# A change to a kernel

A Trainium2 kernel in raw Bass. Each change is traced through the code before it is run; then its result is given, and at the end why.

## The inputs

From the reference program:

~~~python
D_MODEL = 1024
BATCH = 1
SEQ = 1024
DEPTH = 1
DEC_BATCH = 8
DEC_SEQ = 8
PAST_LEN = 8192
PAGE_SIZE = 128
RET_HEADS = 8
RET_DK = 64
RET_DV = D_MODEL // RET_HEADS
RET_CHUNK = 128
ROPE_BASE = 10000.0
LRU_WIDTH = D_MODEL
LRU_BLOCKS = 16
LRU_BW = LRU_WIDTH // LRU_BLOCKS
CONV_W = 4
LRU_C = 8.0
PEER_HEADS = 8
PEER_NKEYS = 128
PEER_N = PEER_NKEYS * PEER_NKEYS
PEER_DKEY = 256
PEER_HALF = PEER_DKEY // 2
PEER_TOPK = 16
PEER_BLOCK = 128
Q_W = RET_HEADS * RET_DK
V_W = RET_HEADS * RET_DV
IN_WIDTH = 2 * Q_W + 2 * V_W + 2 * LRU_WIDTH + 2 * D_MODEL
EPS = 1e-6
kernel_name = "hybrid_retention_rglru_peer_adaln_step"
F32 = jnp.float32
_drawn_inputs = setup_inputs
def setup_inputs(seed: int = 0) -> dict:
    key = jax.random.key(seed)
    ks = jax.random.split(key, 32)
    nrm = lambda k, shape, s: jax.random.normal(k, shape, F32) * s
    gain = lambda k, shape: 1.0 + 0.05 * jax.random.normal(k, shape, F32)
    a0 = jax.random.uniform(ks[17], (DEPTH, LRU_WIDTH), F32, minval=0.9, maxval=0.999)
    return {
        "x_prompt": nrm(ks[0], (BATCH, SEQ, D_MODEL), 1.0),
        "x_sample": nrm(ks[1], (DEC_BATCH, DEC_SEQ, D_MODEL), 1.0),
        "c_prompt": nrm(ks[2], (BATCH, D_MODEL), 1.0),
        "c_sample": nrm(ks[3], (DEC_BATCH, D_MODEL), 1.0),
        "state_ret": nrm(ks[4], (DEPTH, DEC_BATCH, RET_HEADS, RET_DK, RET_DV), 0.5),
        "state_lru": nrm(ks[5], (DEPTH, DEC_BATCH, LRU_WIDTH), 0.5),
        "state_conv": nrm(ks[6], (DEPTH, DEC_BATCH, CONV_W - 1, LRU_WIDTH), 1.0),
        "w_ada": nrm(ks[7], (DEPTH, D_MODEL, 6 * D_MODEL), 0.5 * D_MODEL ** -0.5),
        "b_ada": nrm(ks[8], (DEPTH, 6 * D_MODEL), 0.01),
        "norm1_w": gain(ks[9], (DEPTH, D_MODEL)),
        "w_in": nrm(ks[10], (DEPTH, D_MODEL, IN_WIDTH), D_MODEL ** -0.5),
        "ret_gn_w": gain(ks[11], (DEPTH, V_W)),
        "conv_w": nrm(ks[12], (DEPTH, CONV_W, LRU_WIDTH), CONV_W ** -0.5),
        "conv_b": nrm(ks[13], (DEPTH, LRU_WIDTH), 0.01),
        "lru_wa": nrm(ks[14], (DEPTH, LRU_BLOCKS, LRU_BW, LRU_BW), LRU_BW ** -0.5),
        "lru_ba": nrm(ks[15], (DEPTH, LRU_WIDTH), 0.01),
        "lru_wx": nrm(ks[16], (DEPTH, LRU_BLOCKS, LRU_BW, LRU_BW), LRU_BW ** -0.5),
        "lru_bx": nrm(ks[18], (DEPTH, LRU_WIDTH), 0.01),
        "lru_lambda": jnp.log(a0) - jnp.log1p(-a0),
        "w_out": nrm(ks[19], (DEPTH, D_MODEL, D_MODEL), D_MODEL ** -0.5),
        "norm2_w": gain(ks[20], (DEPTH, D_MODEL)),
        "peer_wq": nrm(ks[21], (DEPTH, D_MODEL, PEER_HEADS * PEER_DKEY), D_MODEL ** -0.5),
        "peer_k1": nrm(ks[22], (DEPTH, PEER_NKEYS, PEER_HALF), PEER_HALF ** -0.5),
        "peer_k2": nrm(ks[23], (DEPTH, PEER_NKEYS, PEER_HALF), PEER_HALF ** -0.5),
        "peer_u": nrm(ks[24], (DEPTH, PEER_N, D_MODEL), D_MODEL ** -0.5),
        "peer_v": nrm(ks[25], (DEPTH, PEER_N, D_MODEL), 1.0),
        "final_norm_w": gain(ks[26], (D_MODEL,)),
    }
def setup_inputs(seed=0):
    import zlib
    import numpy as np
    out = dict(_drawn_inputs(seed))
    spreads = {}
    factors = {'ret_gn_w': 3.738, 'lru_ba': 24.815, 'lru_bx': 8.0}
    for name, (base, spread) in spreads.items():
        noise = np.random.default_rng([zlib.crc32(name.encode()), seed]).standard_normal(out[name].shape)
        drawn = base * np.exp(spread * noise) if base else spread * noise
        out[name] = __import__('jax').numpy.asarray(drawn.astype(out[name].dtype))
    for name, factor in factors.items():
        out[name] = (out[name] * factor).astype(out[name].dtype)
    return out
~~~

## The kernel

This version passes the check below. Parts that the changes do not touch are left out, as marked.

~~~python
import math
from contextlib import ExitStack
import numpy as np
import concourse.bass as bass
from concourse import mybir
F32 = mybir.dt.float32
U32 = mybir.dt.uint32
BF16 = mybir.dt.bfloat16
ALU = mybir.AluOpType
ACT = mybir.ActivationFunctionType
AX = mybir.AxisListType.X
P = 128
D = 1024
KC = D // P
SEQ = 1024
# ... lines 16 to 20 left out
H = 8
# ... lines 22 to 29 left out
NKEY = 128
# ... lines 31 to 33 left out
BANK = 512
STAIRS = ((0, 1, 16, 0), (1, 1, 8, 16), (2, 2, 5, 24), (4, 4, 3, 34), (8, 8, 1, 46))
NCAND = 54
ADA_W = 512
ADA_CH = ADA_W // P
NSLAB = 6 * D // ADA_W
EARLY = (2, 3, 0, 1)
# ... lines 41 to 44 left out
GT = 2 * P
NGRP = SEQ // GT
SG = 0
XG = ((0, GT + TS), (GT + TS, GT), (2 * GT + TS, GT), (3 * GT + TS, GT))
PW = 2 * NKEY
HK = NKEY // 2
VB, SB, VD = 4, 4, 6
QB = P // SB
EB = 4
NSU = H // 2
NUNIT = NGRP * H + NSU
# ... lines 56 to 58 left out
TKU = 17
NU = SEQ + TS
FIRST_Q, LAST_Q = -2, 4 * NGRP - 3
SLOTS = 14
ORDER = (0, 1, 8, 2, 3, 4, 5, 6, 7)
def stages():
# ... lines 65 to 69 left out
    for n, i in enumerate(range(FIRST_Q, LAST_Q + 1)):
        rows.append((i, cuts[n], cuts[n + 1], units[n], units[n + 1], QB))
    return rows
def steps(row):
    _, n0, n1, m0, m1, count = row
    pieces = (m1 - m0) * NPIECE
    for j in range(count):
        yield (range(m0 * NPIECE + pieces * j // count, m0 * NPIECE + pieces * (j + 1) // count),
               range(n0 + (n1 - n0) * j // count, n0 + (n1 - n0) * (j + 1) // count))
def placed():
    done, read = [], []
    for row in stages():
        for pieces, cols in steps(row):
            for x in pieces:
                if x % NPIECE == NPIECE - 1:
                    done.append(cols.start)
                if x % NPIECE == 9:
                    read.append(cols.start)
    return done, read
def tables():
# ... lines 90 to 112 left out
    c = {
# ... lines 114 to 118 left out
        "ident": np.eye(P),
# ... lines 120 to 127 left out
        self.nt = self.n // P
# ... lines 129 to 138 left out
class Chain:
    def __init__(self, eng, sem):
        self.eng, self.sem, self.base, self.k, self.off = eng, sem, 0, 0, None
    def __call__(self, ins):
        self.k += 1
        ins.then_inc(self.sem, 1)
        at = self.base + self.k
        self.eng.wait_ge(self.sem, at if self.off is None else self.off + at)
# ... lines 147 to 154 left out
def program(nc, I, O, S):
    ctx = ExitStack()
    def sem(name):
        return ctx.enter_context(nc.semaphore(name))
    def sb(c, name, shape, dt=F32):
        return c.enter_context(nc.sbuf_tensor(name, shape, dt))
    def bc(ap, axis, shape):
        return ap.unsqueeze(axis).broadcast_to(shape)
    def pslice(z, bank, n):
        return bank[:, n * BANK:n * BANK + z.slices[n][1] - z.slices[n][0]]
    def evac(z, out, bank, func, **kw):
        if z.sample:
            return nc.scalar.activation(out, bank[:, 0:TA], func, **kw)
        two = bank[:, :].rearrange("p (n c) -> p n c", c=BANK)[:, :, 0:CUT]
# ... lines 169 to 172 left out
    with ctx:
        vacc = ctx.enter_context(nc.psum_tensor("vacc", [P, KC, GT], F32))
        scat = [ctx.enter_context(nc.psum_tensor(f"scat{i}", [P, 512], F32)) for i in range(2)]
        tps = ctx.enter_context(nc.psum_tensor("tps", [P, 512], F32))
        nps = ctx.enter_context(nc.psum_tensor("nps", [P, 512], F32))
        vflat = vacc[:, :, :].rearrange("p k t -> p (k t)")
        pj, pk, R = vflat[:, 0:2 * BANK], vflat[:, 2 * BANK:4 * BANK], scat
        dve_chain, act_chain, pool_chain = sem("dve_chain"), sem("act_chain"), sem("pool_chain")
        dl_ = Chain(nc.vector, dve_chain)
# ... lines 182 to 201 left out
        ident = sb(ctx, "ident", [P, P])
# ... lines 203 to 209 left out
        scr = sb(ctx, "scr", [P, 2, 2 * PW])
# ... lines 211 to 218 left out
        oh2 = sb(ctx, "oh2", [P, 2, SB, NKEY], BF16)
        oh1 = sb(ctx, "oh1", [P, EB, SB // 2, HK, 2], BF16)
        oh1w = sb(ctx, "oh1w", [P, 2, 3, SB // 2, HK, 2], BF16)
        e1s, e2s = sb(ctx, "e1s", [P, GT], BF16), sb(ctx, "e2s", [P, GT])
        wpart = sb(ctx, "wpart", [P, GT // SB, 3, SB // 2, 2], BF16)
# ... lines 224 to 232 left out
        scr_, cand_, cid_ = (t[:, :, :].rearrange("p a b -> p (a b)") for t in (scr, cand, cid))
# ... lines 234 to 254 left out
        lruo = carve(e2s, 0, [P, KC, 1 + NB])
# ... lines 256 to 267 left out
        def w_in_load(sp, f, j):
            a, b = (0, CW) if j == 0 else (CW + (j - 1) * P, CW + j * P)
            dst = w_qkv if j == 0 else w_part[j - 1]
            src = I["w_in"][bass.ds(f, 1), :, a:b].rearrange("o (k p) n -> p (o k) n", p=P)
            sp.dma_start(dst[:, :, :], src).then_inc(w_in_sems[j], 16)
        def wab_load(sp, f):
            for q in range(2):
                src = I["wax"][bass.ds(f, 1), 64 * q:64 * q + 64].rearrange("o p a e -> p (o a) e")
                sp.dma_start(wab[64 * q:64 * q + 64, :, 64 * q:64 * q + 64], src).then_inc(wab_in, 16)
        def s0_load(sp, f):
            src = I["state_ret"][:, bass.ds(f, 1)].rearrange("b o k v -> k (b o) v")
            sp.dma_start(S0[:, :, :], src).then_inc(S0_in, 16)
        def slab_load(sp, f):
            src = I["w_ada"][:, bass.ds(f * ADA_W + len(EARLY) * ADA_W, ADA_W)].rearrange("(k p) n -> p k n", p=P)
            sp.dma_start(ada_late[:, :, :], src).then_inc(ada_in[0], 16)
# ... lines 283 to 295 left out
        with nc.Block() as block:
            @block.sync
            def _(sp):
# ... lines 299 to 301 left out
                for dst, src in ((cT, "cT"), (vec, "vec"), (bada, "bada"), (ident, "ident")):
                    sp.dma_start(dst[:], I[src]).then_inc(small_in, 16)
# ... lines 304 to 315 left out
                for dst, src in ((rope_c, "rope_c"), (rope_s, "rope_s"), (dmask, "dmask"), (smask, "smask"), (xi, "xi"),
                                 (zeta, "zeta"), (szeta, "szeta"), (gch, "gch"), (h0, "h0"), (c0, "c0"), (iota, "iota")):
                    sp.dma_start(dst[:], I[src]).then_inc(small_in, 16)
# ... lines 319 to 322 left out
            def _(act):
# ... lines 324 to 335 left out
                def copy_row(i):
# ... lines 337 to 340 left out
                    act.activation(row[u], R[u][0:1 + NB, 0:ADA_W], ACT.Copy).then_inc(row_ready, 1)
# ... lines 342 to 349 left out
                act.activation(rstdB[:, 0:CUT], nps[:, 0:CUT], ACT.Sqrt, bias=epsb[:, 0:1], scale=1.0 / D).then_inc(sd_ready, 1)
                act.activation(rstdB[:, CUT:LATER], tps[:, 0:CUT], ACT.Sqrt, bias=epsb[:, 0:1], scale=1.0 / D).then_inc(sd_ready, 1)
# ... lines 352 to 358 left out
            def _(pe):
                pe.wait_ge(ones_ready, 4)
                pe.wait_ge(act_done, 1)
                def sums(z, lo):
                    for k in range(KC):
                        pe.wait_ge(sq_ready, lo + k + 1)
                        for n, (a, b) in enumerate(z.slices):
                            dst = pslice(z, pj, n) if z.sample else (nps, tps)[n][:, 0:CUT]
# ... lines 367 to 378 left out
                def turn(i):
                    u = i % 2
                    pe.wait_ge(row_ready, i + 1)
                    if i >= 2:
                        pe.wait_ge(mod_read, i - 1)
                    hold(pe)
                    for m in range(ADA_CH):
                        mm = pe.transpose(pk[:, u * 512 + m * 9:u * 512 + (m + 1) * 9], row[u][:, m * P:(m + 1) * P], ident[0:1 + NB, 0:1 + NB])
                    mm.then_inc(row_turned, 1)
# ... lines 388 to 390 left out
                turn(0)
                turn(1)
# ... lines 393 to 395 left out
                turn(2)
                turn(3)
# ... lines 398 to 486 left out
        def mg_load(sp, g, heads):
            n = XG[g][1]
            src = S["mga"] if g == 0 else S["mgb"][:, :, (g - 1) * GT:g * GT]
            sp.dma_start(hn2T[g][:, 0:heads, 0:n], src[0:heads].rearrange("f p t -> p f t")).then_inc(mg_in[g % 2], 16)
# ... lines 491 to 502 left out
        def mixed_high(pe, z, g):
# ... lines 504 to 507 left out
            if g == SG:
                pe.wait_ge(var_free, z.base + H + 1)
                for m in range(KC):
                    for k in range(KC):
                        src = hn2T[g][:, k, GT:] if k < KC - 1 else z.osb[:, GT:]
                        mm = pe.matmul(scat[0][:, m * TS:(m + 1) * TS], wo[:, k, m * P:(m + 1) * P], src, start=(k == 0), stop=(k == KC - 1))
# ... lines 514 to 563 left out
        def tokens_high(act, z, f):
# ... lines 565 to 567 left out
            act.activation(z.tok[:, lo:hi, :], pk[:, 0:(hi - lo) * CW].rearrange("p (t c) -> p t c", c=CW), ACT.Copy).then_inc(pk_free, 1)
        def tokens_low(act, z, f):
# ... lines 570 to 572 left out
            act.activation(z.tok[:, lo:hi, :], pj[:, 0:(hi - lo) * CW].rearrange("p (t c) -> p t c", c=CW), ACT.Copy).then_inc(qkv_ready, 1)
            act.wait_ge(qkv_ready, f + (b + 1))
            act.sem_inc(pj_free, 1)
        def mix_scalar(act, z, f, last):
# ... lines 577 to 579 left out
            if z.sample:
                act.activation(z.xr[:, HIST:HIST + FIRST], pj[:, 0:FIRST], ACT.Copy)
                act.activation(z.xrs[:, :, 0:HIST], c0[:, fs, :].rearrange("p o (b j) -> p (o b) j", j=HIST), ACT.Copy)
                act.activation(z.xrs[:, :, HIST:], seqs(pj[:, FIRST:TA], NS), ACT.Copy).then_inc(xr_ready, 1)
            else:
                act.activation(z.xr[:, 0:HIST], convo[:, fs, 0:HIST].rearrange("p o j -> p (o j)"), ACT.Copy)
                evac(z, z.xr[:, HIST:], pj, ACT.Copy).then_inc(xr_ready, 1)
# ... lines 587 to 628 left out
            for n, (lo, hi) in enumerate(z.slices):
# ... lines 630 to 633 left out
        def qkv_tiles(pe, z, bank, tiles, free, ready):
            pe.wait_ge(*free)
            for t in range(*tiles):
                dst = bank[:, (t - tiles[0]) * CW:(t - tiles[0] + 1) * CW]
# ... lines 638 to 647 left out
        def mix_tensor(pe, z, f, last):
            b = z.base
            use = {"pj": 1, "pk": 1}
            def bank_wait(bank):
                n = 5 if bank == "pj" else 4
                pe.wait_ge(pj_free if bank == "pj" else pk_free, f * n + (n * b + use[bank] + 1))
                use[bank] += 1
            def part(j, bank, s):
                if s >= len(z.slices):
                    return
                if s == 0:
                    pe.wait_ge(w_in_sems[j], f * 16 + (16 * b + 16))
                    bank_wait(bank)
                lo, hi = z.slices[s]
                for k in range(KC):
                    mm = pe.matmul(pslice(z, pj if bank == "pj" else pk, s), w_part[j - 1][:, k, :], z.hnT[:, k, lo:hi], start=(k == 0), stop=(k == KC - 1))
                if s == len(z.slices) - 1:
                    ready, n = (pj_ready, 5) if bank == "pj" else (pk_ready, 4)
                    mm.then_inc(ready, 1)
                    pe.wait_ge(ready, f * n + (n * b + use[bank]))
                    pe.sem_inc(w_used[j], 1)
            def lru_gate(g):
                bank_wait("pj")
                for n, (lo, hi) in enumerate(z.slices):
# ... lines 672 to 682 left out
            def transposes(which, quad):
# ... lines 684 to 687 left out
                for n, (w, t) in enumerate([(which, t) for t in range(*quad)] if which < 2 else [(0, z.nt), (1, z.nt)]):
                    mm = pe.transpose(r[0:DK, n * P:(n + 1) * P], z.qkr[:, t, w, :], ident[:, :])
                mm.then_inc(st_ready, 1)
            def kv(quad):
                r = stage_wait()
                pe.wait_ge(kz_ready, f + (b + 1))
                for n, c in enumerate(range(*quad)):
                    mm = pe.matmul(r[0:DK, n * P:(n + 1) * P], z.kz[:, c, :], z.tok[:, c, P:2 * P], start=True, stop=True)
                mm.then_inc(st_ready, 1)
            def score(quad):
                r = stage_wait()
                pe.wait_ge(qkT_ready, f + (b + 1))
                for n, c in enumerate(range(*quad)):
# ... lines 701 to 721 left out
            def slab_turn():
# ... lines 723 to 725 left out
                for m in range(ADA_CH):
                    mm = pe.transpose(r[:, m * 9:(m + 1) * 9], z.row[:, m * P:(m + 1) * P], ident[0:1 + NB, 0:1 + NB])
                mm.then_inc(st_ready, 1)
            def outp(quad):
                r = stage_wait()
                pe.wait_ge(pT_ready, f + (b + 1))
                for n, c in enumerate(range(*quad)):
# ... lines 733 to 744 left out
            def mean(s, src, wait):
# ... lines 746 to 748 left out
                mm = pe.matmul(r[:, 0:hi - lo], onesm[:, :], src[:, lo:hi], start=True, stop=True)
# ... lines 750 to 806 left out
        def mix_vector(v, z, f, fill):
# ... lines 808 to 935 left out
            for i, (lo, hi) in enumerate(z.slices):
# ... lines 937 to 1026 left out
        sc0 = vbuf[:, :, :].rearrange("p s (h n) -> p (s h) n", n=2 * PW)
        scst = [carve(sqb_, u * 2 * PW, [P, 2 * PW]) for u in range(2)]
# ... lines 1029 to 1031 left out
        done, read = placed()
        wq_in = [sem(f"wq_in{i}") for i in range(4)]
        hn_out, sp_out, sc_in = [sem(f"hn_out{i}") for i in range(2)], [sem(f"sp_out{i}") for i in range(2)], [sem(f"sc_in{i}") for i in range(2)]
        x2_out = sem("x2_out")
        x2_ready, sq_ready2, ssum2, sd2, hn2_ready = (sem(n) for n in ("x2_ready", "sq_ready2", "ssum2", "sd2", "hn2_ready"))
        scaled2, q_ps, qh_ready, s_ps, s_ready, tr_ready, tr_free = (sem(n) for n in ("scaled2", "q_ps", "qh_ready", "s_ps", "s_ready", "tr_ready", "tr_free"))
        tk, dk, pos_ready, hot_ready, idx_ready, max_ready, exp_ready = (sem(n) for n in ("tk", "dk", "pos_ready", "hot_ready", "idx_ready", "max_ready", "exp_ready"))
        landed = [sem(f"landed{i}") for i in range(VD)]
        h_in, v_in = [sem("h_in0"), sem("h_in1")], [sem(f"v_in{i}") for i in range(VB)]
        used, v_used, gelu_ready, tr4_ready, picks_ready, oh_ready, sc_ps, w_evac, vacc_ready, ev_ready = (sem("s4_" + n) for n in (
            "used", "v_used", "gelu_ready", "tr4_ready", "picks_ready", "oh_ready", "sc_ps", "w_evac", "vacc_ready", "ev_ready"))
        x2g_in, sq4_ready, sums_ready, rs_ready, y_ready, y_out, ef_ready, acc_ready, oh2_ready, abs_ready, eq_ready = (sem("s4_" + n) for n in (
            "x2g_in", "sq4_ready", "sums_ready", "rs_ready", "y_ready", "y_out", "ef_ready", "acc_ready", "oh2_ready", "abs_ready", "eq_ready"))
        xs_in, trs_ready, xs_ready, sqs_ready, ns_ready, rss_ready, ys_ready = (sem("s4_" + n) for n in (
            "xs_in", "trs_ready", "xs_ready", "sqs_ready", "ns_ready", "rss_ready", "ys_ready"))
        def batch0(i):
            return (i - FIRST_Q) * QB
        def quarter_place(i):
            return i % 2, 1 if i >= 0 and i % 4 < 2 else 0
        def unit(m):
            if m < NGRP * H:
# ... lines 1053 to 1061 stand in the diff
            return 8 * g + (1 if g > SG else 0)
        def turn_bank(g, t):
            return vflat[:, 0:D] if g > 1 else vflat[:, t * D:(t + 1) * D]
        first_scat = [vflat[:, (2 + h) * BANK:(2 + h) * BANK + SB * HK] for h in range(2)]
        def turns(g, t):
            return 2 * g + t + (1 if g > SG else 0)
        HN_OUT = {2: 48, 3: 16, 4: 64, 5: 32, 6: 80, 7: 48, 8: 32}
        with nc.Block() as block:
            @block.sync
            def _(sp):
                def wq_load(j):
                    if j >= 4:
                        sp.wait_ge(q_ps, j - 3)
                    sp.dma_start(wq[j % 4][:, :, :].rearrange("p k n -> p (k n)"), I["wq"][j % (2 * H)]).then_inc(wq_in[j % 4], 16)
                def x2_store(g):
                    c0, n = XG[g]
                    sp.wait_ge(x2_ready, x2_end(g))
                    sp.dma_start(S["x2"][:, :, c0:c0 + n].rearrange("k p t -> p k t"), x2T[g][:, :, 0:n]).then_inc(x2_out, 16)
                def h_load(t):
                    sp.wait_ge(hn_out[t % 2], HN_OUT[t])
                    sp.wait_ge(used, (t - 1) * P)
                    sp.dma_start(htok[:, t % 2, :], S["hn2"][t]).then_inc(h_in[t % 2], 16)
                def v_stream(g, lo, hi):
# ... lines 1085 to 1135 left out
                sp.wait_ge(x2_out, 16 * NGRP)
                x3_load(0)
                sp.wait_ge(tk, (H - 1) * TKU + 10)
                cut, end = 5 * NKEY // VB // 8, NKEY // VB
                for g in range(NGRP):
                    if g < NGRP - 1:
                        h_load(2 * g + 3)
                    v_stream(g, 0, cut)
                    if g < NGRP - 1:
# ... lines 1145 to 1157 left out
                sp.wait_ge(ys_ready, 1)
                sp.dma_start(O["y"][:, :, SEQ:T].rearrange("k p t -> p k t"), xs).then_inc(xs_in, 16)
                y_store(NGRP - 1)
                sp.wait_ge(y_out, 16 * NGRP)
                sp.wait_ge(xs_in, 32)
            @block.gpsimd
            def _(g):
                def products(m, t):
                    g.wait_ge(pos_ready, m + 1)
                    g.tensor_tensor(hot[:, t, :, :], hot[:, t, :, :], bc(cid[:, t, :], 1, [P, TOPK, NCAND]), ALU.mult).then_inc(hot_ready, 1)
                def gather(n, table, t, col):
                    s = n % VD
                    if n >= VD:
                        g.wait_ge(used, n - VD + 1)
                    hold(g)
# ... lines 1173 to 1186 stand in the diff
                    return min(at, G * GT + h * TOPK - 1)
                for t in range(2):
                    products(0, t)
                for n in range(NU):
                    t = n // P
                    if n % TOPK == 0 and t % 2 == 0:
# ... lines 1193 to 1199 stand in the diff
                                products(m, x)
                for n in range(NU, NU + TS):
                    gather(n, I["peer_v"], NT - 1, n - NU)
            @block.vector
            def _(v):
                dl_(v.tensor_copy(iota4[:, :, :], bc(iota[:, :], 2, [P, NKEY, 2])))
                v.sem_inc(sc_ps, 2)
                def residual(g, between=None):
                    x = x2T[g]
                    v.wait_ge(x_in[g % 2], 16 * (g // 2 + 2))
                    for m in range(KC):
                        v.wait_ge(o2_ready, x2_begin(g) + 2 * (m // 2) + 2)
                        v.scalar_tensor_tensor(x[:, m, 0:GT], vacc[:, m, :], g1T[:, m, 0:1], x[:, m, 0:GT], ALU.mult, ALU.add).then_inc(x2_ready, 1)
                        if between is not None:
                            between()
# ... lines 1215 to 1239 left out
                def ids(m):
                    G, h, nt = unit(m)
                    v.wait_ge(hot_ready, 2 * m + 2 if m < NGRP * H else NGRP * H + m + 1)
# ... lines 1243 to 1245 left out
                def soft_low(G):
                    n = 2 * H if G < NGRP else NSU
# ... lines 1248 to 1250 left out
                def soft_high(G):
                    n = 2 * H if G < NGRP else NSU
                    gv = gw[:, G % 2, :, :, :].rearrange("p t h k -> p (t h) k")[:, 0:n, :]
                    v.wait_ge(exp_ready, G + 1)
                    dl_(v.tensor_reduce(gsum[:, 0:n], gv, AX, ALU.add))
                    dl_(v.reciprocal(gsum[:, 0:n], gsum[:, 0:n]))
                    dl_(v.tensor_tensor(gv, gv, bc(gsum[:, 0:n], 2, [P, n, TOPK]), ALU.mult))
                def piece(x):
                    m, p = divmod(x, NPIECE)
                    G, h, nt = unit(m)
                    at = m * TKU
                    src = sc0[:, h, :] if G == 0 else scr[:, m % 2, :]
                    src = src.rearrange("p (t u n) -> p t u n", u=2, n=NKEY)
                    vals, idxs = gw[:, G % 2, :, h, :], bp
                    if p < 10:
# ... lines 1266 to 1271 stand in the diff
                            ids(m - 1)
                        v.wait_ge(tk, at + p)
                        hold(v)
                        for t in range(nt):
                            a, ix, sr = tv[:, u, t, :], ti[:, u, t, :], src[:, t, u, :]
                            if r == 0:
                                ins = v.max(a[:, 0:8], sr)
                            elif r == 1:
                                ins = v.max_index(ix[:, 0:8], a[:, 0:8], sr)
                            elif r == 2:
                                ins = v.match_replace(sr, a[:, 0:8], sr, LOW)
                            elif r == 3:
                                ins = v.max(a[:, 8:16], sr)
                            else:
                                ins = v.max_index(ix[:, 8:16], a[:, 8:16], sr)
                        ins.then_inc(tk, 1)
                    elif p == 10:
                        v.wait_ge(tk, at + 10)
                        v.tensor_copy(tf[:, :, 0:nt, :], ti[:, :, 0:nt, :])
                        pairs(cand, tv[:, 0, :, :], tv[:, 1, :, :], nt).then_inc(tk, 1)
                    elif p == 11:
                        v.wait_ge(tk, at + 11)
# ... lines 1294 to 1296 left out
                        ins.then_inc(tk, 1)
                        v.wait_ge(tk, at + 12)
# ... lines 1299 to 1301 left out
                        ins.then_inc(tk, 1)
                    elif p == 12:
                        v.wait_ge(tk, at + 13)
# ... lines 1305 to 1307 left out
                        ins.then_inc(tk, 1)
                        v.wait_ge(tk, at + 14)
# ... lines 1310 to 1312 left out
                        ins.then_inc(tk, 1)
                    elif p == 13:
                        v.wait_ge(tk, at + 15)
# ... lines 1316 to 1318 left out
                        ins.then_inc(tk, 1)
                    elif p == 14:
                        v.wait_ge(tk, at + 16)
                        v.tensor_copy(bpf[:, 0:nt, :], bp[:, 0:nt, :])
                        pairs(cid, tf[:, 0, :, :], tf[:, 1, :, :], nt).then_inc(tk, 1)
                    else:
                        v.wait_ge(tk, at + 17)
                        shp = [P, nt, TOPK, NCAND]
                        v.tensor_tensor(hot[:, 0:nt, :, :], iota[:, 0:NCAND].unsqueeze(1).unsqueeze(1).broadcast_to(shp), bc(bpf[:, 0:nt, :], 3, shp), ALU.is_equal).then_inc(pos_ready, 1)
                        if m % H == H - 1 or m == NUNIT - 1:
                            soft_low(G)
                def dot(n):
# ... lines 1331 to 1333 left out
                    elif c == 0:
# ... lines 1335 to 1338 left out
                    s, c = n % VD, n - NU
                    if c == 0:
                        dl_(v.memset(acc[:, :], 0.0))
                    v.wait_ge(used, n)
                    v.wait_ge(landed[s], 16 * (n // VD + 1))
                    v.scalar_tensor_tensor(acc[:, :], rows[:, s, :], dots[(NT - 1) % 3][:, c:c + 1], acc[:, :], ALU.mult, ALU.add).then_inc(used, 1)
                def tile_weights(t, n):
                    w = gw[:, (t // 2) % 2, t % 2, :, :].rearrange("p h k -> p (h k)")
                    v.wait_ge(gelu_ready, t + 1)
                    return v.tensor_tensor(dots[t % 3][:, 0:n], dots[t % 3][:, 0:n], w[:, 0:n], ALU.mult)
                def picks_low(t):
                    u = t % 2
                    e = eidx[:, (t // 2) % 2, u, :]
                    n = [ef[:, w, :].bitcast(U32) for w in range(2)]
                    v.tensor_scalar(n[0], e, 7, None, ALU.logical_shift_right)
                    dl_(v.tensor_scalar(n[1], e, NKEY - 1, None, ALU.bitwise_and))
# ... lines 1355 to 1367 stand in the diff
                        ins = v.tensor_copy(part, d4)
                        if j < 2:
                            dl_(ins)
                            dl_(v.tensor_tensor(d4, d4, part, ALU.subtract))
                    ins.then_inc(picks_ready, 1)
                    v.wait_ge(picks_ready, t + 1)
                def tile_picks(t):
                    picks_low(t)
                    picks_high(t)
                def quarter(row):
                    i = row[0]
                    u, half = quarter_place(i)
                    for j, (pieces, cols) in enumerate(steps(row)):
                        b, h = batch0(i) + j, j % 2
                        if b == 6 * SB:
                            scale(3)
                        if j % EB == 0:
                            k = slice(u * P + j * SB, u * P + (j + EB) * SB)
                            shp = [P, EB * SB // 2, HK, 2]
                            if b:
                                v.wait_ge(oh_ready, b)
                            v.tensor_tensor(oh1[:, :, :, :, :].rearrange("p q a k n -> p (q a) k n"), bc(iota4[:, half * HK:(half + 1) * HK, :], 1, shp),
                                            bc(e1s[:, k].rearrange("p (a n) -> p a n", n=2), 2, shp), ALU.is_equal).then_inc(eq_ready, 1)
                            v.wait_ge(eq_ready, b // EB + 1)
                        v.wait_ge(sc_ps, b + 1)
                        shp = [P, 3, SB // 2, HK, 2]
# ... lines 1394 to 1414 left out
                def mixed_step(at):
                    for x in at[0]:
                        piece(x)
                    for n in at[1]:
                        dot(n)
                plan = stages()
# ... lines 1421 to 1423 left out
                for at in steps(plan[0]):
                    mixed_step(at)
                for at in steps(plan[1]):
                    mixed_step(at)
# ... lines 1428 to 1430 left out
                for u in range(2):
                    v.wait_ge(sp_out[u], 16 * (NSU // 2))
                v.memset(zB.la[:, 0:1], 0.0)
                for half in range(2):
                    if half:
                        ids(H - 1)
                    slots = steps(plan[2 + half])
                    for f in range(half * H // 2, (half + 1) * H // 2):
                        mix_vector(v, zB, f, lambda: mixed_step(next(slots)))
                residual(1)
                v.wait_ge(lo_out, 32)
                soft_high(0)
                picks_low(0)
                slots = steps(plan[4])
                residual(2, lambda: mixed_step(next(slots)))
                picks_high(0)
# ... lines 1447 to 1455 stand in the diff
                for row in plan[7:]:
                    i = row[0]
                    g, q = divmod(i, 4)
                    quarter(row)
                    if i >= 0 and q == 3:
                        finish(g)
                    if i == 10:
                        ids(NUNIT - 1)
                    if i == 11:
                        soft_high(NGRP)
                        tile_weights(NT - 1, TS).then_inc(ef_ready, 1)
                        v.wait_ge(ef_ready, NT)
                    if i == 12:
                        dl_(v.tensor_tensor(sel, ident[:, 0:TS], ident[:, TS:P], ALU.add))
                        v.wait_ge(used, NU + TS)
# ... lines 1471 to 1480 left out
                a4 = tps[:, :].rearrange("p (k b t) -> p k b t", k=KC, t=NS)
                dl_(v.tensor_tensor(ps.rearrange("p k (b t) -> p k b t", t=NS), a4, bc(g2T[:, :, 1:1 + NB], 3, [P, KC, NB, NS]), ALU.mult))
                v.tensor_tensor(xs, xs, ps, ALU.add).then_inc(xs_ready, 1)
                norm(NGRP - 2)
# ... lines 1485 to 1488 left out
                finish(NGRP - 1)
                norm(NGRP - 1)
            @block.scalar
            def _(act):
# ... lines 1493 to 1503 left out
                def root2(g):
                    act.wait_ge(ssum2, g + 1)
                    n = XG[g][1]
                    act.activation(rstd2[:, 0:n], nps[:, 0:n], ACT.Sqrt, bias=epsb[:, 0:1], scale=1.0 / D).then_inc(sd2, 1)
                def shift2(g):
                    for k in range(KC):
                        act.wait_ge(scaled2, x2_begin(g) + k + 1)
                        act.activation(hn2T[g][:, k, 0:GT], hn2T[g][:, k, 0:GT], ACT.Identity, bias=sh2T[:, k, 0:1]).then_inc(hn2_ready, 1)
                def query(g, h, u):
                    act.wait_ge(q_ps, 16 * g + 2 * h + u + 1)
                    if h or g:
                        act.wait_ge(s_ps, scored(8 * g + h - 1) + 1)
                    ins = act.activation(qh[u][:, :], scat[u][:, 0:GT], ACT.Copy)
                    if g == SG:
                        ins = act.activation(qs[:, u, h % NSU, h // NSU, :], scat[u][:, GT:GT + TS], ACT.Copy)
                    ins.then_inc(qh_ready, 1)
                def scores(m):
                    act.wait_ge(s_ps, scored(m) + 1)
                    G, h, nt = unit(m)
# ... lines 1523 to 1529 stand in the diff
                    act.activation(scst[at % 2][:, 0:n], tps[:, lo:lo + n], ACT.Copy).then_inc(s_ready, 1)
                    act.wait_ge(s_ready, scored(m) + 1)
                    act.dma_start(S["sc"][spilled(m)][:, 0:n], scst[at % 2][:, 0:n]).then_inc(sp_out[at % 2], 16)
                def turned(g, t):
                    act.wait_ge(tr_ready, turns(g, t) + 1)
                    if g == 0:
                        act.activation(htok[:, t, :], turn_bank(g, t), ACT.Copy).then_inc(tr_free, 1)
                        return
                    if HN_OUT[2 * g + t] > 16:
                        act.wait_ge(hn_out[t], HN_OUT[2 * g + t] - 16)
                    act.activation(stg[t][:, :], turn_bank(g, t), ACT.Copy).then_inc(tr_free, 1)
                    act.wait_ge(tr_free, turns(g, t) + 1)
                    act.dma_start(S["hn2"][2 * g + t], stg[t][:, :]).then_inc(hn_out[t], 16)
                def turned_sample():
                    act.wait_ge(tr_ready, 2 * SG + 3)
                    act.activation(stg[0][0:TS, :], vflat[0:TS, 0:D], ACT.Copy).then_inc(tr_free, 1)
# ... lines 1546 to 1548 left out
                def expo(G):
                    n = 2 * H if G < NGRP else NSU
# ... lines 1551 to 1556 left out
                def hot2(b0, u, i, q):
# ... lines 1558 to 1560 left out
                    for n in range(SB):
                        k = i * (VB * SB) + (u * P + q * SB + n)
                        ins = act.activation(oh2[:, h, n, :], iota[:, :], ACT.Abs, bias=e2s[:, bass.ds(k, 1)], scale=-1.0)
# ... lines 1564 to 1566 left out
                def evacuate(b0, u, half, i, q, banks=scat):
                    act.wait_ge(sc_ps, b0 + i * VB + (q + 3))
                    act.activation(W[:, half * HK:(half + 1) * HK, bass.ds(i * (VB * SB) + (u * P + q * SB), SB)],
                                   banks[q % 2][:, 0:SB * HK].rearrange("p (t e) -> p e t", t=SB), ACT.Copy).then_inc(w_evac, 1)
                def quarter(i, between=None):
# ... lines 1572 to 1575 left out
                    act.wait_ge(picks_ready, tile + 1)
# ... lines 1577 to 1596 left out
                def root(g):
                    act.wait_ge(sums_ready, 2 * g + 2)
                    act.activation(rs4[:, :], nps[:, 0:GT], ACT.Sqrt, bias=epsb[:, 0:1], scale=1.0 / D).then_inc(rs_ready, 1)
# ... lines 1600 to 1612 left out
                def later(x):
                    if x == 3:
                        squares2(3)
                    elif x == 11:
                        root2(2)
                    elif x == 14:
                        shift2(2)
                def first_hot2(b):
                    act.wait_ge(picks_ready, b // QB + 1)
                    hot2(0, 0, 0, b)
                def scattered(x):
                    if x == 10:
                        root2(3)
                    for b in (2 * x, 2 * x + 1):
                        evacuate(0, 0, 0, 0, b, first_scat)
# ... lines 1628 to 1636 left out
                for m in range(NGRP * H, NUNIT):
# ... lines 1638 to 1640 left out
                for u in range(2):
                    act.wait_ge(sp_out[u], 16 * (NSU // 2))
                tokens_high(act, zB, 0)
                tokens_low(act, zB, 0)
                with act.Fori(0, H - 1) as f:
                    mix_scalar(act, zB, f, False)
                mix_scalar(act, zB, H - 1, True)
                expo(0)
                gelu(0)
                squares2(1)
                root2(1)
                squares2(2)
                shift2(1)
                gelu(1)
                cross(1, later)
                first_hot2(0)
                first_hot2(1)
                act.wait_ge(x2_out, 16 * NGRP)
                cross(2, scattered)
# ... lines 1660 to 1666 stand in the diff
                        expo(g + 1)
                    quarter(4 * g, (lambda: squares(g - 1, 0)) if g else None)
                    if not last:
                        gelu(2 * g + 2)
                    quarter(4 * g + 1, (lambda: squares(g - 1, 1)) if g else None)
                    if not last:
                        quarter(4 * g + 2, (lambda: root(g - 1)) if g else None)
                        gelu(2 * g + 3)
                        if g == NGRP - 2:
                            expo(NGRP)
                        quarter(4 * g + 3)
                        if g == NGRP - 2:
                            gelu(NT - 1, TS)
                root(NGRP - 2)
                act.wait_ge(xs_ready, 1)
                act.activation(sqb[:, 0:2, :].rearrange("p a t -> p (a t)"), htok[:, 0, 0:512], ACT.Square).then_inc(sqs_ready, 1)
                act.wait_ge(ns_ready, 1)
                act.activation(rss[:, :], nps[:, 0:TS], ACT.Sqrt, bias=epsb[:, 0:1], scale=1.0 / D).then_inc(rss_ready, 1)
                squares(NGRP - 1, 0)
                squares(NGRP - 1, 1)
                root(NGRP - 1)
            @block.tensor
            def _(pe):
# ... lines 1690 to 1698 left out
                def sum_squares(g):
                    n = XG[g][1]
                    for k in range(KC):
                        pe.wait_ge(sq_ready2, 2 * g + k // 4 + 1)
                        mm = pe.matmul(nps[:, 0:n], ones[:, :], hn2T[g][:, k, 0:n], start=(k == 0), stop=(k == KC - 1))
# ... lines 1704 to 1715 left out
                def scores(m):
                    G, h, nt = unit(m)
                    pe.wait_ge(s_ready, scored(m))
                    if G < NGRP:
                        pe.wait_ge(small_in, 256)
                        pe.wait_ge(qh_ready, 2 * m + 2)
                        for t in range(nt):
                            for u in range(2):
                                lo = t * PW + u * NKEY
                                mm = pe.matmul(tps[:, lo:lo + NKEY], qh[u][:, t * P:(t + 1) * P], keys[:, u, :], start=True, stop=True)
                    else:
                        for u in range(2):
                            lo = (h % 2) * PW + u * NKEY
                            mm = pe.matmul(tps[:, lo:lo + NKEY], qs[:, u, h, :, :].rearrange("p w t -> p (w t)"), keys[:, u, :], start=True, stop=True)
                    mm.then_inc(s_ps, 1)
                def turned(g, t):
                    if g == 1:
                        pe.wait_ge(x2_ready, x2_end(3))
                    elif g:
                        pe.wait_ge(tr_free, turns(g, t))
                    hold(pe)
                    for j in range(KC):
                        mm = pe.transpose(turn_bank(g, t)[:, j * P:(j + 1) * P], hn2T[g][:, j, t * P:(t + 1) * P], ident[:, :])
                    mm.then_inc(tr_ready, 1)
                def turned_sample():
                    pe.wait_ge(tr_free, 2 * SG + 2)
                    hold(pe)
# ... lines 1743 to 1755 stand in the diff
                    pe.wait_ge(oh_ready, b + 1)
                    pe.wait_ge(oh2_ready, b + 2)
                    pe.wait_ge(w_evac, b + 1)
                    for n in range(SB):
                        for j in range(3):
                            mm = pe.matmul(banks[h][:, n * HK:(n + 1) * HK], oh2[:, h, n, :], oh1w[:, h, j, n // 2, :, n % 2], start=(j == 0), stop=(j == 2), skip_group_check=True)
                    mm.then_inc(sc_ps, 1)
                def quarter(i4, scattering):
                    g, q4 = divmod(i4, 4)
                    def block_steps(i, clear):
                        for s in range(VB):
                            pe.wait_ge(v_in[s], g * (16 * NKEY // VB) + i * 16 + (q4 * (16 * QB // VB) + 16))
                            e1 = slice(s, s + 1) if clear else bass.ds(i * VB + (q4 * QB + s), 1)
                            for k in range(KC):
                                if clear and s == 0 and g and k % 2 == 0:
# ... lines 1771 to 1783 left out
                def sums(g, p):
                    pe.wait_ge(sq4_ready, 2 * g + p + 1)
                    for k in range(KC // 2):
                        mm = pe.matmul(nps[:, 0:GT], ones[:, :], sqb[:, k, :], start=(p == 0 and k == 0), stop=(p == 1 and k == KC // 2 - 1), skip_group_check=True)
                    mm.then_inc(sums_ready, 1)
                def cross(g, between):
                    for h in range(H):
                        query(g, h, 0)
                        between(2 * h)
                        if h:
                            scores(8 * g + h - 1)
                        query(g, h, 1)
                        between(2 * h + 1)
                        if h == 2:
                            turned(g, 0)
                        if h == (2 if g == 1 else 3):
# ... lines 1800 to 1809 stand in the diff
                        batch(b, b, first_scat)
                    if x == 9:
                        sum_squares(3)
                sum_squares(0)
                cross(0, lambda x: None)
                turned_sample()
                for m in range(NGRP * H, NUNIT):
                    scores(m)
                pe.wait_ge(tr_free, 2 * SG + 3)
                pe.wait_ge(qh_ready, 16)
                qkv_high(pe, zB, 0)
                qkv_low(pe, zB, 0)
                with pe.Fori(0, H - 1) as f:
                    mix_tensor(pe, zB, f, False)
                mix_tensor(pe, zB, H - 1, True)
                mixed_high(pe, zB, 1)
                mixed(2)
                turn(0)
# ... lines 1828 to 1832 left out
                pe.wait_ge(s_ready, NUNIT)
                pe.wait_ge(tr_free, NT)
                for g in range(NGRP):
                    last = g == NGRP - 1
# ... lines 1837 to 1840 left out
                    if not last:
                        turn(2 * g + 2)
# ... lines 1843 to 1845 left out
                    if last:
                        pe.wait_ge(acc_ready, 1)
                        for k in range(KC):
                            mm = pe.matmul(tps[:, k * TS:(k + 1) * TS], acc[:, k * P:(k + 1) * P], sel, start=True, stop=True)
# ... lines 1850 to 1852 left out
                    if last:
                        pe.wait_ge(sqs_ready, 1)
                        pe.wait_ge(rs_ready, NGRP - 1)
                        for k in range(KC):
                            mm = pe.matmul(nps[:, 0:TS], ones[:, :], sqb[:, 0:2, :].rearrange("p a t -> p (a t)")[:, k * TS:(k + 1) * TS], start=(k == 0), stop=(k == KC - 1))
                        mm.then_inc(ns_ready, 1)
                    else:
                        turn(2 * g + 3)
# ... lines 1861 to 1863 left out
                sums(NGRP - 1, 0)
                sums(NGRP - 1, 1)
# ... lines 1866 to 1869 left out
SCRATCH = {"mga": (KC, P, TA), "mgb": (KC, P, LATER), "st": (H, DK, P), "x2": (KC, P, T), "hn2": (NT, P, D), "sc": (NUNIT - H, P, 2 * PW)}
def kernel(**inputs):
# ... lines 1872 to 1899 left out
    I = {k: nc.dram_tensor(f"in_{k}", v.shape, F32, kind="ExternalInput").ap() for k, v in arrays.items()}
    O = {k: nc.dram_tensor(f"out_{k}", s, F32, kind="ExternalOutput").ap() for k, s in OUTS.items()}
    S = {k: nc.dram_tensor(f"scratch_{k}", s, F32, kind="Internal").ap() for k, s in SCRATCH.items()}
# ... lines 1903 to 1910 left out
~~~

## The check

Each version is built for the chip and then run in the instruction-level simulator with its race detector on. The run must end, and the outputs must be finite and agree with the reference within bounds. A version can fail by a data race, a semaphore race, a deadlock, NaN or inf, wrong values, a read of memory that it has not written, or a refusal by the build. The simulator fills memory that was never written with NaN and refuses most reads of bytes that still belong to an earlier tile.

## Change 1, to the kernel above

~~~diff
--- before.py
+++ after.py
@@ -1053,9 +1053,11 @@
                 return m // H, m % H, 2
             return NGRP, m - NGRP * H, 1
         def spilled(m):
-            return m - H
+            return m - H - 2
         def scored(m):
             return m if m < H else H + m - NGRP * H if m >= NGRP * H else m + NSU
+        def copied(m):
+            return scored(m) - H - (2 if m < NGRP * H else 0)
         def x2_end(g):
             return 8 * (g + 1) + (1 if g >= SG else 0)
         def x2_begin(g):
@@ -1173,14 +1175,12 @@
                     g.indirect_dma_start(rows[:, s, :], None, table[:, :], bass.IndirectOffsetOnAxis(ap=eidx[:, (t // 2) % 2, t % 2, col:col + 1], axis=0)).then_inc(landed[s], 16)
                 def reload(m):
                     j, n = spilled(m), unit(m)[2] * PW
-                    if j >= 2:
-                        g.wait_ge(tk, (m - 2) * TKU + 10)
-                    at = scored(m) - H
+                    g.wait_ge(tk, (m - 2) * TKU + 10)
+                    at = copied(m)
                     g.wait_ge(sp_out[at % 2], 16 * (at // 2 + 1))
                     g.dma_start(scr[:, m % 2, 0:n], S["sc"][j][:, 0:n]).then_inc(sc_in[m % 2], 16)
                 def reload_at(m):
-                    j = spilled(m)
-                    return 2 * P - 1 if j < 2 else min(read[m - 2] + 8, done[m - 1] + 1)
+                    return min(read[m - 2] + 8, done[m - 1] + 1)
                 def product_at(m, x):
                     G, h, _ = unit(m)
                     at = min(done[m] + VD + 1 + 2 * x, read[m + 1] + VD - 2 if m + 1 < NUNIT else NU - 1)
@@ -1193,7 +1193,7 @@
                         g.wait_ge(idx_ready, (t // 2) * H + (n % P) // TOPK + 1)
                     gather(n, I["peer_u"], t, n % P)
                     for m in range(1, NUNIT):
-                        if m + 1 >= H and m + 1 < NUNIT and n == reload_at(m + 1):
+                        if m + 1 >= H + 2 and m + 1 < NUNIT and n == reload_at(m + 1):
                             reload(m + 1)
                         for x in range(unit(m)[2]):
                             if n == product_at(m, x):
@@ -1266,6 +1266,8 @@
                         u, r = divmod(p, 5)
                         if p == 0 and G == 0:
                             v.wait_ge(s_ready, m + 1)
+                        elif p == 0 and m < H + 2:
+                            v.wait_ge(s_ready, scored(m) + 1)
                         elif p == 0:
                             v.wait_ge(sc_in[m % 2], 16 * (spilled(m) // 2 + 1))
                         if p == 8 and m and m != H:
@@ -1355,13 +1357,13 @@
                     for w in range(2):
                         v.tensor_copy(ef[:, w, :], n[w])
                     tile_weights(t, P).then_inc(ef_ready, 1)
-                def picks_high(t):
+                def picks_high(t, bank=tps):
                     u, d = t % 2, dots[t % 3]
                     v.wait_ge(tr4_ready, t + 1)
                     us = slice(u * P, (u + 1) * P)
-                    v.tensor_copy(e1s[:, us], tps[:, P:2 * P])
-                    v.tensor_copy(e2s[:, us], tps[:, 2 * P:3 * P])
-                    dl_(v.tensor_copy(d[:, :], tps[:, 0:P]))
+                    v.tensor_copy(e1s[:, us], bank[:, P:2 * P])
+                    v.tensor_copy(e2s[:, us], bank[:, 2 * P:3 * P])
+                    dl_(v.tensor_copy(d[:, :], bank[:, 0:P]))
                     for j in range(3):
                         part = wpart[:, u * QB:(u + 1) * QB, j, :, :].rearrange("p b a n -> p b (a n)")
                         d4 = d[:, :].rearrange("p (b n) -> p b n", n=SB)
@@ -1447,9 +1449,10 @@
                 scale(1)
                 residual(3, lambda: mixed_step(next(slots)))
                 picks_low(1)
-                picks_high(1)
-                for at in steps(plan[5]):
+                for n, at in enumerate(steps(plan[5])):
                     mixed_step(at)
+                    if n == 7:
+                        picks_high(1, nps)
                 scale(2)
                 for at in steps(plan[6]):
                     mixed_step(at)
@@ -1523,7 +1526,10 @@
                     if G == 0:
                         act.activation(sc0[:, h, :], tps[:, :], ACT.Copy).then_inc(s_ready, 1)
                         return
-                    at, n = scored(m) - H, nt * PW
+                    if m < H + 2:
+                        act.activation(scr[:, m % 2, :], tps[:, :], ACT.Copy).then_inc(s_ready, 1)
+                        return
+                    at, n = copied(m), nt * PW
                     if at >= 2:
                         act.wait_ge(sp_out[at % 2], 16 * (at // 2))
                     lo = 0 if G < NGRP else (h % 2) * PW
@@ -1660,7 +1666,7 @@
                 cross(3, lambda x: scattered(16 + x))
                 for u in range(2):
                     act.wait_ge(hn_out[u], HN_OUT[6 + u])
-                    act.wait_ge(sp_out[u], 16 * ((NUNIT - H) // 2))
+                    act.wait_ge(sp_out[u], 16 * ((NUNIT - H - 2) // 2))
                 for g in range(NGRP):
                     last = g == NGRP - 1
                     if not last:
@@ -1743,13 +1749,13 @@
                     for j in range(KC):
                         mm = pe.transpose(vflat[0:TS, j * P:(j + 1) * P], hn2T[SG][:, j, GT:], ident[:, :])
                     mm.then_inc(tr_ready, 1)
-                def turn(t):
+                def turn(t, bank=tps):
                     pe.wait_ge(ef_ready, t + 1)
                     if t:
                         pe.wait_ge(picks_ready, t)
                     hold(pe)
                     for w, src in enumerate((dots[t % 3][:, :], ef[:, 0, :], ef[:, 1, :])):
-                        mm = pe.transpose(tps[:, w * P:(w + 1) * P], src, ident[:, :])
+                        mm = pe.transpose(bank[:, w * P:(w + 1) * P], src, ident[:, :])
                     mm.then_inc(tr4_ready, 1)
                 def batch(b, q, banks=scat):
                     h = q % 2
@@ -1800,10 +1806,10 @@
                             turned(g, 1)
                     scores(8 * g + 7)
                 def later(x):
-                    if x == 1:
-                        turn(1)
+                    if x == 5:
+                        turn(1, nps)
+                    elif x == 9:
                         pe.wait_ge(picks_ready, 2)
-                    elif x == 9:
                         sum_squares(2)
                 def scattered(x):
                     for b in (2 * x, 2 * x + 1):
~~~

### Trace

1. The diff, hunk by hunk.
   - Index helpers: `spilled(m)` becomes `m - H - 2`, and `copied(m)` is new.
   - Pool: `reload` always waits on `tk` and uses `copied`. `reload_at` loses its first case, and the loop guard becomes `m + 1 >= H + 2`.
   - Vector `piece`: units 8 and 9 wait on `s_ready` instead of `sc_in`.
   - `picks_high` and `turn` take a bank. Tile 1 uses `nps` instead of `tps`.
   - Vector: `picks_high(1, nps)` moves after step 7 of `plan[5]`.
   - ScalarE `scores`: units 8 and 9 are copied from `tps` straight into `scr[:, m % 2, :]`. The last `sp_out` wait shrinks.
   - `later`: `turn(1, nps)` at x = 5, and the `picks_ready` wait at x = 9 before `sum_squares(2)`.

2. Counts of the spill. `NUNIT` = 4*8+4 = 36. The sample units 32..35 have `scored` 8..11, so `copied` is 0..3. Unit 10 has `scored` 14 and `copied` 4. Unit 31 has `scored` 35 and `copied` 25. The values 0..25 are dense, 13 per parity, and the last wait is 16*((36-8-2)//2) = 208 = 13*16. The earlier waits `16 * (NSU // 2)` = 32 match two sample spills per parity. For unit 10, ScalarE waits `sp_out[0]` >= 32 before overwriting `scst[0]`, which is the sample's total. Each increment is waited for before the next of its parity is issued. Counts agree.

3. Rows and reload counts. Rows `spilled` are 0..25 in a scratch of 28. Writer and reader both index by `spilled(m)`. `reload(10)` waits `sp_out[0]` >= 16*(4//2+1) = 48, which is the third even spill, unit 10's own. Vector waits `sc_in[0]` >= 16 for unit 10, 32 for unit 12, and 16*12 for unit 32. The even reloads 10, 12, ..., 30 are eleven, so 32 is the twelfth. Unit 35 gives 16*(25//2+1) = 208, the thirteenth odd one. Good.

4. Does the direct copy reach the right reader? Unit 8 waits `s_ready` >= scored(8)+1 = 13; unit 9 waits 14. ScalarE increments once per unit in `scored` order: 8 for group 0, 4 sample, then unit 8. The copy covers all 512 columns and `src` splits them as t, u, n as before. `scr` is SBUF and `tps` is PSUM, both legal for ScalarE.

5. Is `scr` overwritten while in use? Outside unit 8's own pieces, the next writer of `scr[0]` is `reload(10)`, which waits `tk` >= 8*17+10 = 146, ten pieces of unit 8 done. Unit 11 waits 163 likewise. Group 0 reads `sc0`, so no piece reads `scr` earlier. `scr_` may be carved by the mixer, in lines left out. The copy of unit 8 follows `shift2(1)` on ScalarE, which waits `scaled2` from Vector's `scale(1)`, after `mix_vector` for all heads. `gelu(1)` also stands before `cross(1)`. The printed mixer work is therefore finished. The carve list itself is not shown.

6. `tps` lost an ordering. Formerly `turn(1)` at x = 1 and its `picks_ready` >= 2 wait preceded `scores(8)`. Now `scores(8)` runs at h = 1, before `turn(1)` at x = 5. Can it overwrite `tps` while `picks_high(0)` reads it? `scores(8)` waits `qh_ready` >= 18. ScalarE's `query(1, 0, 1)` follows `shift2(1)`, which waits `scaled2` for group 1. Vector issues `scale(1)` after `picks_high(0)`, whose `tps` copies end in a `dl_` wait. The chain `scaled2` to `qh_ready` closes this collision. Between scores, `s_ready` >= scored(m) keeps PE off `tps` while ScalarE reads it.

7. `nps`. Its previous content is group 1's sum, read by `root2(1)`, which ScalarE does before `shift2(1)`. PE reaches x = 5 after `scores(9)`, which waits `qh_ready` >= 20, so that read is over. `turn` writes columns 0..383 of the 512 with three transposes into one bank, in fp32. Vector reads `bank[:, 0:P]`, `P:2P` and `2P:3P` after `tr4_ready` >= 2. The next writer is `sum_squares(2)` at x = 9, immediately after `picks_ready` >= 2. `root2(2)` at x = 11 waits for its sum. No two engines meet in the bank.

8. Is picks data kept across the eight steps? `turn(1)` reads `dots[1]` and `ef`. Steps before `picks_high` handle later units, and any dots would be tile 2, in `dots[2]`. The next `picks_low` is later. Before the quarter rows, `e1s`, `e2s` and `wpart` of half 1 are written only in `picks_high(1)`, and `first_hot2` with b = 0, 1 waits only `picks_ready` >= 1 and uses half 0.

9. Can the move deadlock? PE blocks at x = 9 until Vector passes step 7 of `plan[5]`. By then PE has issued `scores` 8 to 11. Vector's first steps need unit 8 through `s_ready` 13, supplied at h = 1, and perhaps unit 9 through 14, supplied at h = 2 before x = 5. Dots from 256 need `idx_ready` 9, set by `ids(8)` in piece 8 of unit 9, which is 25 pieces into unit 8. Reaching that in 8 of 32 steps would take about 100 pieces in the row, over six units. The cuts are left out, but 28 units remain for the rows from `plan[5]`. Eight steps at an even share stay near unit 8.

10. Pool on that path. After gather 255 it does `products(8, t)`, since `product_at` is capped at `G * GT + h * TOPK - 1` = 255. That waits `pos_ready` 9, from unit 8's last piece. Formerly `reload(8)` and `reload(9)` stood before it; now nothing does. `reload_at(10)` = min(read[8]+8, done[9]+1) is the same formula as before. Of the dots, its gather needs only those at least six behind. No cycle appears.

11. `turn(1)` itself waits `ef_ready` 2, set in `picks_low(1)`, after `residual(3)`. Vector gets there without anything PE issues in `cross(1)`: the earlier placement at x = 1 needed the same. Its wait `picks_ready` >= 1 is met. `turned(1, 0)` comes after x = 5 and still waits `x2_ready` for group 3 before writing vacc banks.

12. Weighing. The riskiest new access is PE's earlier write of `tps` in `scores(8)` after the removed wait; the `scaled2`, `shift2(1)`, `qh_ready` chain closes it. The `nps` reuse is closed by `pe.wait_ge(picks_ready, 2)`. What remains uncertain is the unseen carves on `scr_` and the stage cuts. The forecast is a pass.

Verdict before the run: it passes the check (chance of passing: 84 in 100).

### Result

The version passed the check. It also gave the right result on a Trainium2 chip.

## Why change 1 passed

A near version failed with a data race:

~~~text
PsumBankConflict: PSUM bank conflict (core 0): DVE READ(vacc) and the earlier PE WRITE(vacc) both use PSUM bank 2, partitions 0-31, and nothing orders them: the earlier instruction is PE instruction #2938 and engine DVE is only synchronized with PE instructions through #2926.
Prior Instruction I-24808 :  PE Matmult out=[dt.float32@vacc_set+1408:[[2048, 128], [1, 128]]] in=[dt.float32@ident_set:[[128, 128], [1, 128]], dt.float32@W_set+2944:[[32768, 128], [1, 128]]] start_tensor_calc=True stop_tensor_calc=True is_transpose=True tile_size=(128, 128) tile_position=(0, 0) 
[cut]
~~~

From that version to this one:

~~~diff
--- before.py
+++ after.py
@@ -1065,5 +1065,5 @@
         def turn_bank(g, t):
             return vflat[:, 0:D] if g > 1 else vflat[:, t * D:(t + 1) * D]
-        first_scat = [vflat[:, (2 + h) * BANK:(3 + h) * BANK] for h in range(2)]
+        first_scat = [vflat[:, (2 + h) * BANK:(2 + h) * BANK + SB * HK] for h in range(2)]
         def turns(g, t):
             return 2 * g + t + (1 if g > SG else 0)
@@ -1453,5 +1453,5 @@
                     mixed_step(at)
                     if n == 7:
-                        picks_high(1, first_scat[0])
+                        picks_high(1, nps)
                 scale(2)
                 for at in steps(plan[6]):
@@ -1808,6 +1808,7 @@
                 def later(x):
                     if x == 5:
-                        turn(1, first_scat[0])
+                        turn(1, nps)
                     elif x == 9:
+                        pe.wait_ge(picks_ready, 2)
                         sum_squares(2)
                 def scattered(x):
~~~

The fragile place is the pick transposes of tile 1. They leave `tps`, so PE can run `scores(8)` and later scores before Vector takes them. They need a bank that nothing overwrites until `picks_high(1, nps)` has read it. After `root2(1)`, `nps` is idle until `sum_squares(2)`, and `pe.wait_ge(picks_ready, 2)` stands directly before that call.

The near version used `first_scat[0]`, which is bank 2 of `vacc`. In `cross(1, later)`, `between(5)` issues `turn(1, ...)`, and the same h = 2 pass then issues `turned(1, 0)` and `turned(1, 1)`. The latter fills vacc columns 1024 to 2047. Its transpose for j = 3 starts at 1024 + 384 = 1408, the `vacc_set+1408` of I-24808. The DVE reader is cut from the message, but the numbers fit `picks_high(1, first_scat[0])`: the eight transposes of `turned(1, 0)` and the first four of `turned(1, 1)` lead from #2926 to #2938, so #2926 fits the last transpose of `turn(1, ...)`, which raises the `tr4_ready` that this reader waits for. No `picks_ready` wait stood between the two PE calls.

The new bank is what separates them; the restored wait at x = 9 protects `nps` from its own next writer. `nps` without that wait was not run. The message gives the rule, an unordered DVE read and PE write in one bank, and the Trainium skill's PSUM page says such accesses, when simultaneous, raise an error on the chip.

The old `tps` data of tile 0 is safe too: `scores(8)` needs `qh_ready` 18, which follows `shift2(1)`, `scaled2` and hence `picks_high(0)`.

The trace in hindsight. The forecast was right. Step 7 decided it: it follows `nps` from `root2(1)` through `turn(1, nps)` to `sum_squares(2)` behind `picks_ready` 2. Step 6 closes the early `scores(8)` by a real chain. 

Step 5 left the `scr_` carves open. Steps 8 and 9 rested on left-out stage cuts: that early dots stay in tile 2, and that the first eight steps of `plan[5]` stay near unit 8. The 32 steps that step 9 gives that row are not supported either: the printed `QB` count belongs to the quarter rows, which `plan[7:]` runs, and the count of `plan[5]` is left out. Step 10's place for `products(8, t)` also depends on the cuts; the cap alone gives at most 255. The passing run shows no fault from those doubts in the simulator, and the chip run gave the right result.

To carry over. When a transpose result moves to another PSUM bank and its reader is delayed, list every later PE write to that bank up to the reader's completion wait, including calls made after the callback in the same loop pass.
